# A change to a kernel

A Trainium2 kernel in raw Bass. Each change is traced through the code before it is run; then its result is given, and at the end why.

## The inputs

From the reference program:

~~~python
D_MODEL = 1024
BATCH = 1
SEQ = 256
DEPTH = 1
NORM_EPS = 1e-5
GLA_HEADS = 4
GLA_DK = 128
GLA_DV = 256
GLA_GATE_RANK = 16
GLA_TAU = 16.0
GLA_CHUNK = 64
SWA_Q_HEADS = 16
SWA_KV_HEADS = 2
SWA_GROUP = SWA_Q_HEADS // SWA_KV_HEADS
SWA_HEAD_DIM = 64
SWA_WINDOW = 128
ROPE_THETA = 10000.0
N_EXPERTS = 32
TOP_K = 4
D_FF = D_MODEL
SWIGLU_LIMIT = 7.0
SWIGLU_ALPHA = 1.702
MOE_BLOCK = 256
SPLIT_SIZES = (
    GLA_HEADS * GLA_DK,
    GLA_HEADS * GLA_DK,
    GLA_HEADS * GLA_DV,
    GLA_HEADS * GLA_DV,
    GLA_GATE_RANK,
    SWA_Q_HEADS * SWA_HEAD_DIM,
    SWA_KV_HEADS * SWA_HEAD_DIM,
    SWA_KV_HEADS * SWA_HEAD_DIM,
    D_MODEL,
    D_MODEL,
)
D_IN = sum(SPLIT_SIZES)
kernel_name = "hybrid_gla_swa_sink_moe"
_drawn_inputs = setup_inputs
def setup_inputs(seed: int = 0) -> dict:
    key = jax.random.key(seed)
    ks = jax.random.split(key, 20)
    f32 = jnp.float32
    L = DEPTH
    def nrm(k, shape, scale):
        return jax.random.normal(k, shape, f32) * scale
    return {
        "x": nrm(ks[0], (BATCH, SEQ, D_MODEL), 1.0),
        "g_mix": 1.0 + nrm(ks[1], (L, D_MODEL), 0.02),
        "w_in": nrm(ks[2], (L, D_MODEL, D_IN), D_MODEL ** -0.5),
        "b_in": nrm(ks[3], (L, D_IN), 0.02),
        "w_gla_gate": nrm(ks[4], (L, GLA_GATE_RANK, GLA_HEADS * GLA_DK), GLA_GATE_RANK ** -0.5),
        "b_gla_gate": nrm(ks[5], (L, GLA_HEADS * GLA_DK), 0.5),
        "g_gla_head": 1.0 + nrm(ks[6], (L, GLA_DV), 0.02),
        "w_gla_out": nrm(ks[7], (L, GLA_HEADS * GLA_DV, D_MODEL), (GLA_HEADS * GLA_DV) ** -0.5),
        "sinks": nrm(ks[8], (L, SWA_Q_HEADS), 1.0),
        "w_swa_out": nrm(ks[9], (L, SWA_Q_HEADS * SWA_HEAD_DIM, D_MODEL), (SWA_Q_HEADS * SWA_HEAD_DIM) ** -0.5),
        "w_out": nrm(ks[10], (L, D_MODEL, D_MODEL), D_MODEL ** -0.5),
        "g_ffn": 1.0 + nrm(ks[11], (L, D_MODEL), 0.02),
        "w_router": nrm(ks[12], (L, D_MODEL, N_EXPERTS), D_MODEL ** -0.5),
        "b_router": nrm(ks[13], (L, N_EXPERTS), 0.01),
        "w_e1": nrm(ks[14], (L, N_EXPERTS, D_MODEL, 2 * D_FF), D_MODEL ** -0.5),
        "b_e1": nrm(ks[15], (L, N_EXPERTS, 2 * D_FF), 0.01),
        "w_e2": nrm(ks[16], (L, N_EXPERTS, D_FF, D_MODEL), D_FF ** -0.5),
        "b_e2": nrm(ks[17], (L, N_EXPERTS, D_MODEL), 0.01),
        "g_final": 1.0 + nrm(ks[18], (D_MODEL,), 0.02),
    }
def setup_inputs(seed=0):
    import zlib
    import numpy as np
    out = dict(_drawn_inputs(seed))
    spreads = {}
    factors = {'g_gla_head': 3.36, 'sinks': 3.502, 'b_e1': 8.0, 'b_e2': 8.0, 'g_final': 2.907}
    for name, (base, spread) in spreads.items():
        noise = np.random.default_rng([zlib.crc32(name.encode()), seed]).standard_normal(out[name].shape)
        drawn = base * np.exp(spread * noise) if base else spread * noise
        out[name] = __import__('jax').numpy.asarray(drawn.astype(out[name].dtype))
    for name, factor in factors.items():
        out[name] = (out[name] * factor).astype(out[name].dtype)
    return out
~~~

## The kernel

This version passes the check below. Parts that the changes do not touch are left out, as marked.

~~~python
from contextlib import ExitStack
import numpy as np
import concourse.bass as bass
from concourse import mybir
ALU = mybir.AluOpType
ACT = mybir.ActivationFunctionType
F32 = mybir.dt.float32
F32R = mybir.dt.float32r
BF16 = mybir.dt.bfloat16
U32 = mybir.dt.uint32
I32 = mybir.dt.int32
AX_X = mybir.AxisListType.X
P = 128
D = 1024
SEQ = 256
TT = SEQ // P
KT = D // P
# ... lines 18 to 23 left out
QH, HD = 16, 64
KVW = 256
HALF = HD // 2
QSCALE = HD ** -0.5
# ... lines 28 to 30 left out
NE = 32
TOPK = 4
SLOTS = 64
PASSES = SEQ // SLOTS
LIMIT = 7.0
ALPHA = 1.702
FT = D // P
BW = 512
NSLOT = 16
SLOTW = 2048
RING0 = 10
W_SLOTS = [1, 2, 4, 6, 8]
H_SLOTS = [3, 5, 7, 9]
HTL_SLOT = 0
CHW = 2 * SLOTW
NCHUNK = NSLOT // 2
CH1, CH2 = 4, 2
# ... lines 48 to 53 stand in the diff
NU = 2 * NB
KH = KT // 2
GATES_DONE = 2 * (BLOCKS.index("gb1") + 1)
SKVW = 384
TOKEN_MAJOR = {"sq0", "sq1", "skv", "gv0", "gv1", "gr0", "gr1", "wo0", "wo1"}
BIAS_ROWS = ["sq0", "sq1", "skv", "gv0", "gv1", "gr0", "gr1"]
NPJ = 3
# ... lines 61 to 64 left out
T_ID = 0
# ... lines 66 to 72 left out
T_THR = T_IOTA + SLOTS
T_HOT = T_THR + PASSES
NTAB = T_HOT + NE
def tables():
# ... lines 77 to 89 left out
    t[:, T_IOTA:T_IOTA + SLOTS] = np.arange(SLOTS)[None, :]
    t[:, T_THR:T_THR + PASSES] = np.arange(PASSES)[None, :] * SLOTS
# ... lines 92 to 94 left out
def program(nc, x, wblk, wskv, wgate, cv, rows, brow, tab, wrout, be1, be2, gfin, wexp, out):
    with ExitStack() as ctx:
        def sb(name, shape, dt=F32):
            return ctx.enter_context(nc.sbuf_tensor(name, shape, dt))
        def sem(name):
            return ctx.enter_context(nc.semaphore(name))
        shapes = {"HT": [P, KT, SEQ], "GV": [P, TT, D], "GR": [P, TT, D], "SQ": [P, TT, D], "SQR": [P, TT, D]}
        with ExitStack() as rounded:
            slots_R = [rounded.enter_context(nc.sbuf_tensor(f"slot{n}_R", [P, SLOTW], F32R)) for n in range(NSLOT)]
# ... lines 104 to 118 stand in the diff
        CV = sb("CV", [P, NCV])
        ROW = sb("ROW", [P, NROW])
        TAB = sb("TAB", [P, NTAB])
        WR = sb("WR", [P, KT, NE])
        BE1 = sb("BE1", [3 * NE, 2 * D], BF16)
        SM = sb("SM", [P, 168])
        NBI = sb("NBI", [P, 1], I32)
        tail = [RING0 * SLOTW]
        def in_tail(n):
            tail[0] += n
            assert tail[0] <= NSLOT * SLOTW
# ... lines 130 to 135 left out
        ident = TAB[:, T_ID:T_ID + P]
# ... lines 137 to 158 left out
        S_CNT, S_CMP, S_NP = small(152, 1), small(153, PASSES), small(157, 1)
        IDX = [sb(f"IDX{i}", [P, 8], U32) for i in range(TT)]
        RSR, DIAG = SIG[:, 0:SEQ], SIG[:, BW:BW + SEQ]
        def feature(t):
            return t[:].rearrange("p i d -> p (i d)").rearrange("p (k t) -> p k t", k=KT)
        def slot(s, rounded=False):
            return slots_R[s][:] if rounded else ring[:, s * SLOTW:(s + 1) * SLOTW]
        HTL, HTL_R = (slot(HTL_SLOT, r).rearrange("p (k t) -> p k t", k=KT) for r in (False, True))
# ... lines 167 to 171 left out
        HTf = HT[:].rearrange("p k t -> p (k t)")
        xn = GV
        xnT = HT
        GRf = GR[:].rearrange("p i d -> p (i d)")
        RK = GRf[:, 0:TT * 129].rearrange("p (i e) -> p i e", i=TT)
        GT_ = GRf[:, 264:264 + TT * NE].rearrange("p (i e) -> p i e", i=TT)
        LG = GRf[:, 328:328 + TT * NE].rearrange("p (i e) -> p i e", i=TT)
        MK = GRf[:, 392:392 + TT * NE].rearrange("p (i e) -> p i e", i=TT)
# ... lines 180 to 186 stand in the diff
        SQRf = SQR[:].rearrange("p i d -> p (i d)")
        SQf = SQ[:].rearrange("p i d -> p (i d)")
        XP = [a.bitcast(BF16).rearrange("p (i d) -> p i d", i=TT)
              for a in (SQRf[:, 0:D], SQRf[:, D:2 * D], GRf[:, D:2 * D])]
        REST = SQf.rearrange("p (i d) -> p i d", i=TT)
        XT = SQf[:, 0:512].rearrange("p (k c) -> p k c", k=KT)
        GLU, LIN, SGM = SQf[:, 512:1024], SQf[:, 1024:1536], SQf[:, 1536:2048]
        PTf = PTG[:].rearrange("p h b t -> p (h b t)")
        AT = PTf[:, 0:512]
        Y = PTf[:, 512:1024]
        SELG = PTf[:, 1024:1280].rearrange("p (i r c) -> p i r c", i=TT, r=2)
        SEL = PTf[:, 1280:1344].bitcast(BF16).rearrange("p (i c) -> p i c", i=TT)
        SELE = PTf[0:3 * NE, 1344:1376].bitcast(BF16)
        KDf = KD[:].rearrange("p i d -> p (i d)")
        KTf = KTT[:].rearrange("p g t -> p (g t)")
        MIX = [SIG[:, 0:BW], SIG[:, BW:D], KVf, KDf]
        GB = [PTf[:, 0:BW], PTf[:, BW:D], PTf[:, D:D + BW], KTf]
        SELT = BRW[:, 0, 0:SEQ]
        OUTB = GV
        PS = ctx.enter_context(nc.psum_tensor("PS", [P, 8, 512], F32))
        def bk(b, w=512, p=P):
            return PS[0:p, b, 0:w]
        x_in, ident_in, tab_in, cv_in, row_in = sem("x_in"), sem("ident_in"), sem("tab_in"), sem("cv_in"), sem("row_in")
        wg_in, wr_in, be1_in, be2_in, gfin_in = sem("wg_in"), sem("wr_in"), sem("be1_in"), sem("be2_in"), sem("gfin_in")
        unit_in = [sem(f"unit_in{q}") for q in range(len(W_SLOTS))]
        hi_ready = sem("hi_ready")
        lo_v, lo_p = sem("lo_v"), sem("lo_p")
        first_used = sem("first_used")
        bias_in = [sem(f"bias_in{q}") for q in range(2)]
        pj_full = [sem(f"pj_full{b}") for b in range(NPJ)]
        pj_free = [sem(f"pj_free{b}") for b in range(NPJ)]
        ssq0, var0, sd0 = sem("ssq0"), sem("var0"), sem("sd0")
        diag_ready, rsr_full, xt_full, ht_raw, ht_hi, ht_ready = (
            sem("diag_ready"), sem("rsr_full"), sem("xt_full"), sem("ht_raw"), sem("ht_hi"), sem("ht_ready"))
        lr_full, lr_ready, z_full, z_ready = sem("lr_full"), sem("lr_ready"), sem("z_full"), sem("z_ready")
        qrot_ready, qt_full, qt_ready = sem("qrot_ready"), sem("qt_full"), sem("qt_ready")
        krot_ready, kt_full, kt_ready = sem("krot_ready"), sem("kt_full"), sem("kt_ready")
        gate_neg, gate_sp, decay_in, decay_out = sem("gate_neg"), sem("gate_sp"), sem("decay_in"), sem("decay_out")
        gla_ops, gla_sc, gla_pt, gla_o, gla_sq, gla_var, gla_sd, gla_oa = (
            sem("gla_ops"), sem("gla_sc"), sem("gla_pt"), sem("gla_o"), sem("gla_sq"), sem("gla_var"), sem("gla_sd"), sem("gla_oa"))
        gla_zero = sem("gla_zero")
        gr_sig, gr_ready = sem("gr_sig"), sem("gr_ready")
        oat_full, oat_hi, oat_lo = sem("oat_full"), sem("oat_hi"), sem("oat_lo")
        obt_full, obt_hi, obt_lo = sem("obt_full"), sem("obt_hi"), sem("obt_lo")
        sw_s, sw_masked, sw_max, sw_exp = sem("sw_s"), sem("sw_masked"), sem("sw_max"), sem("sw_exp")
        sw_t, sw_ptA, sw_ptV, sw_o, sw_out = sem("sw_t"), sem("sw_ptA"), sem("sw_ptV"), sem("sw_o"), sem("sw_out")
        x_in1, lg_read = sem("x_in1"), sem("lg_read")
        rsf, xg_ready, out_a = sem("rsf"), sem("xg_ready"), sem("out_a")
        ht_lo_p, gr_half, be2_ready, ssqh, rp1, rp2 = (
            sem("ht_lo_p"), sem("gr_half"), sem("be2_ready"), sem("ssqh"), sem("rp1"), sem("rp2"))
        mix_ready, mix_hi, mix_lo = sem("mix_ready"), sem("mix_hi"), sem("mix_lo")
        ssq1, var1, sd1, xn_ready, xnT_full, xnT_ready, lg_full = (
            sem("ssq1"), sem("var1"), sem("sd1"), sem("xn_ready"), sem("xnT_full"), sem("xnT_ready"), sem("lg_full"))
# ... lines 240 to 245 stand in the diff
        y_ready, at_full, at_ready = sem("y_ready"), sem("at_full"), sem("at_ready")
        selg_ready, selT_full, selT_a, selT_b = sem("selg_ready"), sem("selT_full"), sem("selT_a"), sem("selT_b")
        sele_ready, xp1, rest1, xp2, xp3, be1_ready = (
            sem("sele_ready"), sem("xp1"), sem("rest1"), sem("xp2"), sem("xp3"), sem("be1_ready"))
        moe_done, xf_ready, ssqf, varf, sdf, out_ready, out_done = (
            sem("moe_done"), sem("xf_ready"), sem("ssqf"), sem("varf"), sem("sdf"), sem("out_ready"), sem("out_done"))
        scattered = sem("scattered")
        qt_cp, selg_raw, lin_ready = sem("qt_cp"), sem("selg_raw"), sem("lin_ready")
        dve_step, act_step = sem("dve_step"), sem("act_step")
# ... lines 255 to 261 left out
        def unit_width(u):
            return KH * (SKVW if BLOCKS[u // 2] == "skv" else BW)
# ... lines 264 to 266 left out
            n = sum(by_pool(m) == by_pool(u) for m in range(u + 1))
            eng.wait_ge(lo_p if by_pool(u) else lo_v, n + by_pool(u))
            if u == 0:
                eng.wait_ge(lo_p, 1)
        def landed(eng, u):
            fills = sum(w_slot(n) == w_slot(u) for n in range(u + 1))
            eng.wait_ge(unit_in[w_slot(u)], 16 * fills)
# ... lines 274 to 279 stand in the diff
            elif BLOCKS[u // 2] == "skv":
                eng.wait_ge(lr_full, 1)
            else:
                eng.wait_ge(pj_full[u % NPJ], u // NPJ + 1)
        def evacuated(eng, u):
            eng.wait_ge(pj_free[u % NPJ], u // NPJ + 1)
        @block.sync
        def _(sp):
            for i in range(TT):
                sp.dma_start(X[:, i, :], x[i * P:(i + 1) * P, :]).then_inc((x_in, x_in1)[i], 16)
            def bias(n):
                sp.dma_start(BRW[:, n % 2, :], brow[n:n + 1, :].partition_broadcast(P)).then_inc(bias_in[n % 2], 16)
            def first_chunk(c):
                s, dst = slot_of(c)
                if c == 0:
                    sp.wait_ge(gla_o, GH)
                    sp.wait_ge(sw_out, NGRP)
                if EARLY <= c < NCHUNK:
                    for n in (2 * s, 2 * s + 1):
                        if n in W_SLOTS:
# ... lines 300 to 307 stand in the diff
                if u >= len(W_SLOTS):
                    multiplied(sp, u - len(W_SLOTS))
                if BLOCKS[u // 2] == "skv":
                    sp.dma_start(w_unit(u), wskv[u % 2]).then_inc(unit_in[w_slot(u)], 16)
                else:
                    sp.dma_start(w_unit(u), wblk[u - 2 * (u >= 6)]).then_inc(unit_in[w_slot(u)], 16)
                if u == 0:
                    sp.dma_start(TAB[:, T_SWA:NTAB], tab[:, T_SWA:NTAB]).then_inc(tab_in, 16)
                if u in (1, 2):
                    bias(u - 1)
                for n in range(2, len(BIAS_ROWS)):
                    last = BLOCKS.index(BIAS_ROWS[n - 2])
                    if u == 2 * last + 7:
                        evacuated(sp, 2 * last)
                        evacuated(sp, 2 * last + 1)
                        bias(n)
                if u >= GATES_DONE + 2 and (u - GATES_DONE) % 2 == 0 and early < EARLY:
                    first_chunk(early)
                    early += 1
# ... lines 327 to 337 stand in the diff
            passes = sp.value_load(NBI[0:1, 0:1], min_val=1, max_val=PASSES)
            with sp.If(passes > 1):
                with sp.Fori(1, passes) as b:
                    with sp.Fori(0, NE // UNROLL) as i:
                        load_body(b * (NE // UNROLL) + i, i * UNROLL)
            for i in range(TT):
                sp.wait_ge(out_ready, i + 1)
                sp.dma_start(out[i * P:(i + 1) * P, BW:D], OUTB[:, i, BW:D]).then_inc(out_done, 16)
                if i == 0:
                    sp.wait_ge(out_a, 1)
                    sp.dma_start(out[0:P, 0:BW], OUTB[:, 0, 0:BW]).then_inc(out_done, 16)
            sp.wait_ge(out_done, 2 * 16 * TT)
        @block.gpsimd
        def _(pool):
# ... lines 352 to 356 left out
            pool.dma_start(ROW[:], rows.partition_broadcast(P)).then_inc(row_in, 16)
            pool.dma_start(WG[0:RANK, :], wgate).then_inc(wg_in, 16)
            pool.dma_start(WR[:], wrout).then_inc(wr_in, 16)
            def gr_finish(u):
                n, m = (u - 14) // 2, u % 2
                part = GR[:, m, n * BW:(n + 1) * BW]
                pool.wait_ge(gr_sig, u - 13)
                nc.gpsimd.tensor_tensor(part, part, SIG[:, m * BW:(m + 1) * BW], ALU.mult).then_inc(gr_half, 1)
# ... lines 365 to 368 left out
            for u in range(NU):
# ... lines 370 to 374 left out
                    pool.wait_ge(row_in, 16)
                if u in (19, 20):
                    gr_finish(u - 5)
                if u == 21:
                    gr_finish(16)
                    gr_finish(17)
                if u == 27:
# ... lines 382 to 393 stand in the diff
            pe.wait_ge(ident_in, 16)
            pe.wait_ge(x_in, 16)
            pe.wait_ge(x_in1, 16)
            for a in range(4):
                for q in range(4):
                    k, i = 2 * a + q // 2, q % 2
                    last = nc.tensor.transpose(PS[:, 4 + a, q * P:(q + 1) * P], X[:, i, k * P:(k + 1) * P], ident)
                last.then_inc(xt_full, 1)
                if a == 1:
                    pe.wait_ge(diag_ready, TT)
                    for i in range(TT):
                        last = mm(PS[:, 3, i * P:(i + 1) * P], TAB[:, T_ONE:T_ONE + P], DIAG[:, i * P:(i + 1) * P],
# ... lines 406 to 414 left out
            def dense(i, hooks={}):
# ... lines 416 to 418 left out
                w = KVW if name == "skv" else BW
                width = SKVW if name == "skv" else BW
                banks = []
                for kh in range(2):
# ... lines 423 to 425 left out
                    if name[:2] == "wo":
                        pe.wait_ge(mix_lo, 2 * (kh + 1))
                    def chain(dst, left, right):
                        for k in range(KH):
                            for a, b in ((0, 0), (1, 0), (0, 1)):
                                last = mm(dst, left(k, a), right(k, b), start=(kh == 0 and k == 0 and a + b == 0 and first),
                                          stop=(kh == 1 and k == KH - 1 and b == 1), skip_group_check=True)
                        return last
                    for half in range(2):
# ... lines 435 to 437 left out
                        first = True
                        if token:
                            last = chain(bk(b, w), lambda k, p: src[p][:, KH * kh + k, half * P:(half + 1) * P],
                                         lambda k, p: ws[p][:, k * width:k * width + w])
                        else:
                            for f in range(2):
                                first = f == 0
# ... lines 445 to 449 left out
                        elif half == 1 and name != "skv":
                            last.then_inc(first_used, 1)
                        if half == 1 and name == "skv":
                            first = True
                            last = chain(PS[:, 3, 0:SEQ], lambda k, p: ws[p][:, k * width + KVW:(k + 1) * width],
# ... lines 455 to 458 left out
            def transpose16(get_src, full):
                for a in range(4):
                    for q in range(4):
                        k, i = 2 * a + q // 2, q % 2
                        last = nc.tensor.transpose(PS[:, 4 + a, q * P:(q + 1) * P], get_src(i, k), ident)
                    last.then_inc(full, 1)
            def first_block():
                banks = [pj_bank(), pj_bank()]
                for u in range(2):
                    for a, b in ((0, 0), (1, 0), (0, 1)):
# ... lines 469 to 471 left out
                        elif a:
# ... lines 473 to 531 left out
            def values(n):
# ... lines 533 to 538 left out
                for hh in range(HG):
                    for st in range(i + 1):
                        last = mm(PS[:, 3, hh * HD:(hh + 1) * HD], PTS[:, n % 2, hh, st * P:(st + 1) * P],
                                  KVRAW[:, st, P + kv * HD:P + (kv + 1) * HD], start=(st == 0), stop=(st == i))
# ... lines 543 to 560 left out
            def gla_scores():
# ... lines 562 to 564 left out
                for h in range(GH):
                    w0, w1, w2 = (w[:, h * SEQ:(h + 1) * SEQ] for w in (W0, W1, W2))
                    gq, gk = GQT[:, h * SEQ:(h + 1) * SEQ], GKT[:, h * SEQ:(h + 1) * SEQ]
                    mm(PS[:, 4 + h, 0:P], w0[:, 0:P], w0[:, P:SEQ], start=True, stop=True)
                    for i in range(TT):
                        c = P + i * P
                        t0 = i * P
                        mm(PS[0:64, 4 + h, c:c + 64], w1[:, t0:t0 + 64], w1[:, t0 + 64:t0 + 128], start=True, stop=True)
                        for q in range(2):
                            s0 = t0 + 64 * q
                            mm(PS[64 * q:64 * q + 32, 4 + h, c + 64:c + 96], w2[:, s0:s0 + 32], w2[:, s0 + 32:s0 + 64],
                               start=True, stop=True)
                        for q in range(4):
                            s0 = t0 + 32 * q
                            last = mm(PS[32 * q:32 * q + 32, 4 + h, c + 96:c + 128], gk[:, s0:s0 + 32], gq[:, s0:s0 + 32],
                                      start=True, stop=True)
                last.then_inc(gla_sc, 1)
            def gla_output():
# ... lines 583 to 585 left out
                for h in range(GH):
                    v = slice(h * GDV, (h + 1) * GDV)
                    mm(PS[:, 4 + h, 0:GDV], PTG[:, h, 1, :], GV[:, 0, v], start=True, stop=True)
                    mm(PS[:, 4 + h, GDV:2 * GDV], PTG[:, h, 0, :], GV[:, 0, v], start=True, stop=False)
                    last = mm(PS[:, 4 + h, GDV:2 * GDV], PTG[:, h, 2, :], GV[:, 1, v], start=False, stop=True)
# ... lines 591 to 602 left out
            def new_x_t(n):
                for i in range(TT):
                    evacuated(pe, 2 * (NB - 2 + n) + i)
                    for k in range(KH * n, KH * (n + 1)):
                        q = 2 * (k % 2) + i
                        last = nc.tensor.transpose(PS[:, 4 + k // 2, q * P:(q + 1) * P], X[:, i, k * P:(k + 1) * P], ident)
                        if i == TT - 1 and k % 2 == 1:
                            last.then_inc(xnT_full, 1)
            def logits(n):
                if n == 0:
                    pe.wait_ge(xnT_ready, 2)
                for k in range(KH * n, KH * (n + 1)):
                    if k % 2 == 0:
                        pe.wait_ge(xnT_ready, k // 2 + 1)
                    for i in range(TT):
                        last = mm(PS[:, 4 + i, 0:NE], xnT[:, k, i * P:(i + 1) * P], WR[:, k, :],
                                  start=(k == 0), stop=(k == KT - 1))
                return last
# ... lines 621 to 627 stand in the diff
            residual(1, 0)
            tri, ones = TAB[:, T_TRI:T_TRI + P], TAB[:, T_ONE:T_ONE + P]
            pe.wait_ge(mask_ready, 1)
            mm(PS[:, 4, 0:NE], tri, MK[:, 0, :], start=True, stop=True)
            mm(PS[:, 4, NE:2 * NE], tri, MK[:, 1, :], start=True, stop=False)
            mm(PS[:, 4, NE:2 * NE], ones, MK[:, 0, :], start=False, stop=True)
# ... lines 634 to 640 stand in the diff
                        last = mm(PS[:, 7, k * SLOTS:(k + 1) * SLOTS], XP[n // TT][:, n % TT, k * P:(k + 1) * P],
                                  SEL[:, n % TT, :], start=(n == 0), stop=(n == 3 * TT - 1))
                last.then_inc(xg_full, 1)
            def scatter(i):
                for n in range(2):
                    rows = slice(n * SLOTS, (n + 1) * SLOTS)
                    last = mm(bk(2 * i + n), SELT[rows, i * P:(i + 1) * P], Y[rows, :],
                              start=False, stop=True, skip_group_check=True)
                return last
            def both_halves(b, lhsT, rhs, start, stop):
                for g in range(2):
                    last = mm(PS[g * SLOTS:(g + 1) * SLOTS, b, :], lhsT, rhs[:, g * 512:(g + 1) * 512],
                              start=start, stop=stop)
                return last
            pe.wait_ge(xp3, 1)
            pe.wait_ge(rp2, 1)
            pe.wait_ge(sel_ready, 1)
# ... lines 658 to 714 stand in the diff
            pe.wait_ge(selT_b, total + 1)
            for i in range(TT):
                scatter(i).then_inc(moe_done, 1)
        @block.scalar
        def _(act):
            fn = nc.scalar.activation
            steps = [0]
            def link(ins):
                steps[0] += 1
                ins.then_inc(act_step, 1)
                act.wait_ge(act_step, steps[0])
# ... lines 726 to 738 left out
            for i in range(TT):
                act.wait_ge((x_in, x_in1)[i], 16)
                fn(SQ[:, i, :], X[:, i, :], ACT.Square, accum_out=S_SS[:, i:i + 1]).then_inc(ssq0, 1)
# ... lines 742 to 754 left out
            def feature_major(i, dst, c, func):
                for half in range(2):
                    u = 2 * i + half
                    act.wait_ge(pj_full[u % NPJ], u // NPJ + 1)
                    for f in range(2):
                        n = 2 * half + f
                        last = fn(dst[half][:, f * SEQ:(f + 1) * SEQ], PS[:, u % NPJ, f * SEQ:(f + 1) * SEQ], func,
# ... lines 762 to 769 left out
            link(fn(W1, W0, ACT.Exp))
            fn(W1, W1, ACT.Ln, bias=1.0).then_inc(gate_sp, 1)
            feature_major(3, [GQT[:, c * BW:(c + 1) * BW] for c in range(2)], C_BQ, ACT.Identity)
            split(11)
            split(12)
            feature_major(4, [GKT[:, c * BW:(c + 1) * BW] for c in range(2)], C_BK, ACT.Identity)
# ... lines 776 to 792 left out
            def gr_sigmoid(u):
# ... lines 794 to 797 left out
                fn(SIG[:, m * BW:(m + 1) * BW], GR[:, m, n * BW:(n + 1) * BW], ACT.Sigmoid).then_inc(gr_sig, 1)
# ... lines 799 to 822 left out
            def high_t(dst, full, done):
                for a in range(4):
                    act.wait_ge(full, a + 1)
                    fn(dst[:, 2 * a:2 * a + 2, :], PS[:, 4 + a, :].rearrange("p (k t) -> p k t", k=2), ACT.Copy).then_inc(done, 1)
# ... lines 827 to 859 left out
            for u in range(2 * NB - 4, 2 * NB):
                n, i = (u - 2 * NB + 4) // 2, u % 2
                evacuated(act, u)
                fn(SQ[:, i, n * BW:(n + 1) * BW], X[:, i, n * BW:(n + 1) * BW], ACT.Square,
                   accum_out=S_SQ[:, 2 * i + n:2 * i + n + 1]).then_inc(ssq1, 1)
            act.wait_ge(var1, 1)
            fn(S_SD, S_VAR, ACT.Sqrt).then_inc(sd1, 1)
            for n, i in enumerate((1, 0)):
                act.wait_ge(xn_ready, n + 1)
                fn(XP[0][:, i, :], xn[:, i, :], ACT.Copy).then_inc(xp1, 1)
            act.wait_ge(rp1, 1)
            fn(XP[1][:, 1, :], REST[:, 1, :], ACT.Copy).then_inc(xp2, 1)
            act.wait_ge(rest1, 1)
            fn(XP[1][:, 0, :], REST[:, 0, :], ACT.Copy).then_inc(xp2, 1)
            for i in range(TT):
                act.wait_ge(top_ready, i + 1)
                fn(S_EG[i], S_V8[i][:, 0:TOPK], ACT.Exp, bias=S_NV[i], accum_out=S_ES4[i]).then_inc(eg_ready, 1)
            act.wait_ge(np_ready, 1)
            passes = act.value_load(NBI[0:1, 0:1], min_val=1, max_val=PASSES)
            with act.Fori(0, passes) as b:
                with act.Fori(0, NE) as e:
# ... lines 881 to 883 left out
                    act.wait_ge(at_full, done + 1)
                    fn(AT, bk(4), ACT.Copy).then_inc(at_ready, 1)
                    act.wait_ge(selT_full, done + 1)
                    act.wait_ge(scattered, done + 1)
                    fn(SELT[0:SLOTS, :], PS[0:SLOTS, 5, 0:SEQ], ACT.Copy).then_inc(selT_a, 1)
                    act.wait_ge(chunk_used, done * CH + CH)
                    fn(Y, bk(6), ACT.Copy).then_inc(y_ready, 1)
# ... lines 891 to 899 left out
            def first_half(i):
                act.wait_ge(rsf, i + 1)
                act.wait_ge(xg_ready, 2 * i + 1)
                fn(OUTB[:, i, 0:BW], X[:, i, 0:BW], ACT.Copy, scale=S_RS[:, i:i + 1]).then_inc(out_a, 1)
# ... lines 904 to 910 left out
            act.dma_start(out[P:2 * P, 0:BW], OUTB[:, 1, 0:BW]).then_inc(out_done, 16)
        @block.vector
        def _(dve):
            v = nc.vector
            steps = [0]
            def link(ins):
                steps[0] += 1
                ins.then_inc(dve_step, 1)
                dve.wait_ge(dve_step, steps[0])
# ... lines 920 to 929 left out
            for i in range(TT):
                v.tensor_scalar(DIAG[:, i * P:(i + 1) * P], ident, S_RS[:, i:i + 1], None, ALU.mult).then_inc(diag_ready, 1)
# ... lines 932 to 964 left out
            def token_major(u, dst, w, done=None):
# ... lines 966 to 969 left out
                v.tensor_tensor(dst, bk(u % NPJ, w), BRW[:, n % 2, 0:w], ALU.add).then_inc(pj_free[u % NPJ], 1)
# ... lines 971 to 1057 left out
            v.tensor_copy(KTT[:].rearrange("p g t -> p (g t)"), bk(3)).then_inc(kt_ready, 1)
# ... lines 1059 to 1098 left out
            for n in range(NGRP + 2):
                u = 10 + n
                evac = u % 2 == 1 and u < 18
                if evac:
                    dst, c = (GV, (u - 10) // 2 * BW) if u < 14 else (GR, (u - 14) // 2 * BW)
# ... lines 1104 to 1156 left out
            for i in (13, 14):
                for half in range(2):
# ... lines 1159 to 1161 left out
                    v.tensor_tensor(MIX[c], bk(u % NPJ), MIX[c], ALU.mult).then_inc(pj_free[u % NPJ], 1)
                biases(i - 13)
                rest(2 * i + 6)
            def mix_rest(c):
                dve.wait_ge(mix_hi, c + 1)
                v.tensor_tensor(MIX2[1][:, 2 * c:2 * c + 2, :].rearrange("p k t -> p (k t)"), MIX[c],
                                MIX2[0][:, 2 * c:2 * c + 2, :].bitcast(F32).rearrange("p k t -> p (k t)"),
                                ALU.subtract).then_inc(mix_lo, 1)
            for i in (15, 16):
                for half in range(2):
# ... lines 1172 to 1174 left out
                    v.tensor_tensor(GB[c], bk(u % NPJ), GB[c], ALU.mult).then_inc(pj_free[u % NPJ], 1)
# ... lines 1176 to 1179 left out
                if i == 15:
                    biases(2)
                    v.memset(Y, 0.0).then_inc(y_ready, 1)
                    rest(36)
            v.memset(SELT[0:SLOTS, :], 0.0).then_inc(selT_a, 1)
            v.memset(SELT[SLOTS:P, :], 0.0).then_inc(selT_b, 1)
            gffn = col(C_GFFN, KT)
            for i in (17, 18):
                for m in range(TT):
                    u = 2 * i + m
                    xs = X[:, m, (i - 17) * BW:(i - 16) * BW]
                    dve.wait_ge(pj_full[u % NPJ], u // NPJ + 1)
                    v.tensor_tensor(xs, bk(u % NPJ), xs, ALU.add).then_inc(pj_free[u % NPJ], 1)
                if i == 18:
                    dve.wait_ge(ssq1, 2 * TT)
                    link(v.tensor_reduce(S_SS, S_SQ.rearrange("p (i n) -> p i n", i=TT), AX_X, ALU.add))
                    v.tensor_scalar(S_VAR, S_SS, 1.0 / D, EPS, ALU.mult, ALU.add).then_inc(var1, 1)
# ... lines 1197 to 1201 left out
            link(v.reciprocal(S_RS, S_SD))
            def norm(i):
                v.tensor_scalar(xn[:, i, :], X[:, i, :], S_RS[:, i:i + 1], None, ALU.mult).then_inc(xn_ready, 1)
            norm(1)
            dve.wait_ge(lg_full, 1)
# ... lines 1207 to 1214 left out
            link(last)
# ... lines 1216 to 1218 left out
            link(last)
            for i in range(TT):
                last = v.tensor_copy(S_IF[i], IDX[i][:])
            link(last)
            top = [P, TT, TOPK, NE]
            experts = TAB[:, T_IOTA:T_IOTA + NE].unsqueeze(1).unsqueeze(1).broadcast_to(top)
            indices = SM[:, 114:114 + 8 * TT].rearrange("p (i k) -> p i k", i=TT)[:, :, 0:TOPK]
            link(v.tensor_tensor(OH, experts, indices.unsqueeze(3).broadcast_to(top), ALU.is_equal))
            v.tensor_reduce(MK, OH.rearrange("p i k e -> p i e k"), AX_X, ALU.add).then_inc(mask_ready, 1)
            dve.wait_ge(xp1, 2)
            v.tensor_tensor(REST[:, 0, :], xn[:, 0, :], XP[0][:, 0, :], ALU.subtract).then_inc(rest1, 1)
            dve.wait_ge(mask_ready, 1)
            link(v.tensor_scalar(BIG, MK, -1e6, 1e6, ALU.mult, ALU.add))
            dve.wait_ge(rank_full, 1)
            link(v.tensor_tensor(RK[:, :, 0:NE], BIG, PS[:, 4, 0:TT * NE].rearrange("p (i e) -> p i e", i=TT), ALU.add))
            iota = TAB[:, T_IOTA:T_IOTA + SLOTS].unsqueeze(1).broadcast_to([P, TT, SLOTS])
            iota2 = TAB[:, T_IOTA:T_IOTA + SLOTS].unsqueeze(1).unsqueeze(1).broadcast_to([P, TT, 2, SLOTS])
            def spread(a):
                return a.broadcast_to([P, a.shape[1], SLOTS])
            def spread2(a):
                return a.unsqueeze(3).broadcast_to([P, TT, 2, SLOTS])
            def hot(a):
                return TAB[0:3 * NE, a].broadcast_to([3 * NE, SLOTS])
            v.tensor_tensor(SEL, iota, spread(RK[:, :, 0:1]), ALU.is_equal).then_inc(sel_ready, 1)
            v.tensor_copy(SELE, hot(slice(T_HOT, T_HOT + 1))).then_inc(sele_ready, 1)
            dve.wait_ge(xp2, 2)
            v.tensor_tensor(XP[2][:, 0, :], REST[:, 0, :], XP[1][:, 0, :], ALU.subtract).then_inc(xp3, 1)
            v.memset(RK[:, :, PASSES * NE:PASSES * NE + 1], 1e6)
# ... lines 1247 to 1253 stand in the diff
            x_bank = PS[:, 7, :].rearrange("p (k c) -> p k c", k=KT)
            dve.wait_ge(xg_full, 1)
            v.tensor_tensor(XT, x_bank, spread(gffn.unsqueeze(2)), ALU.mult).then_inc(xt_ready, 1)
            dve.wait_ge(eg_ready, TT)
            for i in range(TT):
                last = v.reciprocal(S_RG[i], S_ES4[i])
            link(last)
            for i in range(TT):
                last = v.tensor_scalar(S_GT[i], S_EG[i], S_RG[i], None, ALU.mult)
            link(last)
            gates = SM[:, 144:144 + 4 * TT].rearrange("p (i k) -> p i k", i=TT)
            link(v.tensor_tensor(OG, OH, gates.unsqueeze(3).broadcast_to(top), ALU.mult))
            link(v.tensor_reduce(GT_, OG.rearrange("p i k e -> p i e k"), AX_X, ALU.add))
            dve.wait_ge(xp3, 1)
            dve.wait_ge(rp2, 1)
            v.memset(LIN, 0.0).then_inc(act_ready, 1)
            dve.wait_ge(np_ready, 1)
            passes = dve.value_load(NBI[0:1, 0:1], min_val=1, max_val=PASSES)
            with dve.Fori(0, passes) as b:
                with dve.Fori(0, NE) as e:
                    done = b * NE + e
                    dve.wait_ge(chunk_used, done * CH + 1)
                    v.tensor_tensor(SEL, iota, spread(RK[:, :, bass.ds(done + 1, 1)]), ALU.is_equal).then_inc(sel_ready, 1)
                    v.tensor_tensor(SELG, iota2, spread2(RK[:, :, bass.ds(done, 1)]), ALU.is_equal).then_inc(selg_raw, 1)
                    v.tensor_copy(SELE, hot(bass.ds(T_HOT + (e + 1) % NE, 1))).then_inc(sele_ready, 1)
                    dve.wait_ge(selg_raw, done + 1)
                    v.tensor_tensor(SELG, SELG, spread2(GT_[:, :, bass.ds(e, 1)]), ALU.mult).then_inc(selg_ready, 1)
                    dve.wait_ge(chunk_used, done * CH + CH1)
                    dve.wait_ge(act_ready, done + 1)
                    v.tensor_scalar(GLU, bk(4), LIMIT, None, ALU.min).then_inc(glu_ready, 1)
                    v.tensor_scalar(LIN, bk(5), -LIMIT, LIMIT, ALU.max, ALU.min).then_inc(u_read, 1)
                    dve.wait_ge(glu_ready, done + 1)
                    dve.wait_ge(u_read, done + 1)
                    v.scalar_tensor_tensor(LIN, LIN, 1.0, GLU, ALU.add, ALU.mult).then_inc(lin_ready, 1)
                    dve.wait_ge(lin_ready, done + 1)
                    dve.wait_ge(sgm_ready, done + 1)
                    v.tensor_tensor(LIN, LIN, SGM, ALU.mult).then_inc(act_ready, 1)
                    dve.wait_ge(xg_full, done + 2)
                    v.tensor_tensor(XT, x_bank, spread(gffn.unsqueeze(2)), ALU.mult).then_inc(xt_ready, 1)
                    dve.wait_ge(selT_full, done + 1)
                    dve.wait_ge(scattered, done + 1)
                    v.tensor_copy(SELT[SLOTS:P, :], PS[SLOTS:P, 5, 0:SEQ]).then_inc(selT_b, 1)
            dve.wait_ge(gfin_in, 16)
            for i in range(TT):
                dve.wait_ge(moe_done, i + 1)
                for n in range(2):
                    dve.wait_ge(ssqf, 2 * i + max(n, i) + 1)
                    if n == 1 - i:
                        link(v.tensor_tensor(S_SS[:, i:i + 1], S_SQ[:, 2 * i:2 * i + 1], S_SQ[:, 2 * i + 1:2 * i + 2], ALU.add))
                        v.tensor_scalar(S_VAR[:, i:i + 1], S_SS[:, i:i + 1], 1.0 / D, EPS, ALU.mult, ALU.add).then_inc(varf, 1)
                    v.tensor_tensor(X[:, i, n * BW:(n + 1) * BW], bk(2 * i + n), SIG[:, n * BW:(n + 1) * BW],
# ... lines 1305 to 1309 left out
                v.tensor_scalar(OUTB[:, i, BW:D], X[:, i, BW:D], S_RS[:, i:i + 1], None, ALU.mult).then_inc(out_ready, 1)
def kernel(**inputs):
# ... lines 1312 to 1314 left out
    x = f["x"].reshape(SEQ, D)
# ... lines 1316 to 1324 left out
    def columns(name):
        if name[:2] in ("gl", "sw", "wo"):
            w = f[{"gl": "w_gla_out", "sw": "w_swa_out", "wo": "w_out"}[name[:2]]][0]
            n = int(name[-1]) * BW
            return w[:, n:n + BW]
        n = at[name[:2]] + (int(name[2]) * BW if len(name) > 2 else 0)
        return w_in[:, n:n + BW]
# ... lines 1332 to 1375 left out
~~~

## The check

Each version is built for the chip and then run in the instruction-level simulator with its race detector on. The run must end, and the outputs must be finite and agree with the reference within bounds. A version can fail by a data race, a semaphore race, a deadlock, NaN or inf, wrong values, a read of memory that it has not written, or a refusal by the build. The simulator fills memory that was never written with NaN and refuses most reads of bytes that still belong to an earlier tile. The race detector takes semaphore waits and drains, with what follows from them, as order. Queue order serves between TensorE's matmuls and transposes, except in the row-tile case below; on another engine it does not order a compute instruction's write after an earlier compute instruction's read, whatever the distance. It also counts as data races, when nothing orders them, two engines on one PSUM bank and 32-partition quadrant, reads included; two matmuls from different row tiles of one tiling mode into one bank and quadrant; and two Pool instructions in which different Q7 cores both read or both write the same 16 partitions, the cores being counted from each operand's start partition. A wait on an engine's compute instruction covers its earlier compute instructions. Most reads of SBUF or PSUM bytes last written under another tensor's name are refused, padding included.

## Change 1, to the kernel above

~~~diff
--- before.py
+++ after.py
@@ -48,6 +48,8 @@
 CH = CH1 + CH2
 UNROLL = 4
 EARLY = (NSLOT - RING0) // 2
+EXTRA = 2
+HELD = NCHUNK + EXTRA
 BLOCKS = ["sq0", "sq1", "skv", "gq", "gk", "gv0", "gv1", "gr0", "gr1", "ga0", "ga1", "gb0", "gb1",
           "glao0", "glao1", "swao0", "swao1", "wo0", "wo1"]
 NB = len(BLOCKS)
@@ -104,15 +106,17 @@
             HT_R, GV_R, GR_R, SQ_R, SQR_R = [
                 rounded.enter_context(nc.sbuf_tensor(name + "_R", shape, F32R)) for name, shape in shapes.items()]
         ring = sb("ring", [P, NSLOT * SLOTW])
-        HT = sb("HT", shapes["HT"])
-        GV = sb("GV", shapes["GV"])
+        EXT0 = sb("EXT0", [P, CHW])
+        HT = EXT0[:, 0:SLOTW].rearrange("p (k t) -> p k t", k=KT)
+        GV = EXT0[:, SLOTW:CHW].rearrange("p (i d) -> p i d", i=TT)
         GR = sb("GR", shapes["GR"])
         SQ = sb("SQ", shapes["SQ"])
         SQR = sb("SQR", shapes["SQR"])
-        X = sb("X", [P, TT, D])
-        SIG = sb("SIG", [P, D])
-        KVRAW = sb("KVRAW", [P, TT, KVW])
-        KD = sb("KD", [P, TT, 4 * HD])
+        EXT1 = sb("EXT1", [P, CHW])
+        X = EXT1[:, 0:SLOTW].rearrange("p (i d) -> p i d", i=TT)
+        SIG = EXT1[:, SLOTW:SLOTW + D]
+        KVRAW = EXT1[:, SLOTW + D:SLOTW + D + TT * KVW].rearrange("p (i d) -> p i d", i=TT)
+        KD = EXT1[:, CHW - TT * 4 * HD:CHW].rearrange("p (i d) -> p i d", i=TT)
         KTT = sb("KTT", [P, 2, SEQ])
         PTG = sb("PTG", [P, GH, 3, P])
         BRW = sb("BRW", [P, 2, BW])
@@ -180,7 +184,7 @@
         OH = GRf[:, 456:456 + TT * TOPK * NE].rearrange("p (i k e) -> p i k e", i=TT, k=TOPK)
         BIG = GRf[:, 712:712 + TT * NE].rearrange("p (i e) -> p i e", i=TT)
         KVf = KVRAW[:].rearrange("p i d -> p (i d)")
-        OG = KVf[:, 0:TT * TOPK * NE].rearrange("p (i k e) -> p i k e", i=TT, k=TOPK)
+        OG = OH
         BE1R = HTf[0:NE, :]
         BE2R = HTf[NE:2 * NE, 0:D].rearrange("p (g w) -> p g w", g=2)
         BE2 = BRW[0:3 * NE, :, SEQ:2 * SEQ].bitcast(BF16)
@@ -240,6 +244,8 @@
         top_ready, eg_ready, mask_ready, rank_full, gat_ready, gatT_full, gatT_ready, np_ready = (
             sem("top_ready"), sem("eg_ready"), sem("mask_ready"), sem("rank_full"), sem("gat_ready"), sem("gatT_full"), sem("gatT_ready"), sem("np_ready"))
         slot_in = [sem(f"slot_in{s}") for s in range(NCHUNK)]
+        ext_in = [sem(f"ext_in{n}") for n in range(EXTRA)]
+        resid_done, cnt_read = sem("resid_done"), sem("cnt_read")
         chunk_used = sem("chunk_used")
         sel_ready, xg_full, xt_ready = sem("sel_ready"), sem("xg_full"), sem("xt_ready")
         u_read, glu_ready, sgm_ready, act_ready = sem("u_read"), sem("glu_ready"), sem("sgm_ready"), sem("act_ready")
@@ -274,6 +280,8 @@
         def slot_of(c):
             s = (RING0 // 2 + c) % NCHUNK
             return s, ring[:, s * CHW:(s + 1) * CHW]
+        def refill(c):
+            return slot_of(c - EXTRA)
         def multiplied(eng, u):
             if u % 2 == 0:
                 eng.wait_ge(first_used, u // 2 + 1)
@@ -300,8 +308,6 @@
                             multiplied(sp, NU - len(W_SLOTS) + W_SLOTS.index(n))
                         elif n in H_SLOTS:
                             multiplied(sp, NU - len(H_SLOTS) + H_SLOTS.index(n))
-                if c >= NCHUNK:
-                    sp.wait_ge(chunk_used, c - NCHUNK + 1)
                 sp.dma_start(dst, wexp[c]).then_inc(slot_in[s], 16)
             early = 0
             for u in range(NU):
@@ -327,11 +333,23 @@
             assert early == EARLY
             def load_body(turn, e0):
                 for c in range(UNROLL * CH):
-                    s, dst = slot_of(c)
+                    s, dst = refill(c)
                     sp.wait_ge(chunk_used, turn * (UNROLL * CH) + c - NCHUNK + 1)
                     sp.dma_start(dst, wexp[e0 * CH + c]).then_inc(slot_in[s], 16)
-            for c in range(EARLY, UNROLL * CH):
+            for c in range(EARLY, NCHUNK):
                 first_chunk(c)
+            sp.wait_ge(lg_full, 1)
+            sp.wait_ge(xp1, 2)
+            sp.wait_ge(rest1, 1)
+            sp.wait_ge(rp1, 1)
+            sp.dma_start(EXT0[:], wexp[NCHUNK]).then_inc(ext_in[0], 16)
+            sp.wait_ge(resid_done, 1)
+            sp.wait_ge(ssq1, 2 * TT)
+            sp.dma_start(EXT1[:], wexp[NCHUNK + 1]).then_inc(ext_in[1], 16)
+            for c in range(HELD, UNROLL * CH):
+                s, dst = refill(c)
+                sp.wait_ge(chunk_used, c - (HELD if c < HELD + NCHUNK else NCHUNK) + 1)
+                sp.dma_start(dst, wexp[c]).then_inc(slot_in[s], 16)
             with sp.Fori(1, NE // UNROLL) as i:
                 load_body(i, i * UNROLL)
             sp.wait_ge(np_ready, 1)
@@ -382,12 +400,12 @@
                     multiplied(pool, GATES_DONE - 1)
                     pool.dma_start(BE1R, be1).then_inc(be1_in, 16)
                     pool.dma_start(BE2R, be2.rearrange("e (g w) -> e g w", g=2)).then_inc(be2_in, 16)
-            pool.wait_ge(mix_lo, 4)
-            pool.dma_start(SIG[:], gfin.partition_broadcast(P)).then_inc(gfin_in, 16)
             pool.wait_ge(xp1, 1)
             nc.gpsimd.tensor_tensor(REST[:, 1, :], xn[:, 1, :], XP[0][:, 1, :], ALU.subtract).then_inc(rp1, 1)
             pool.wait_ge(xp2, 1)
             nc.gpsimd.tensor_tensor(XP[2][:, 1, :], REST[:, 1, :], XP[1][:, 1, :], ALU.subtract).then_inc(rp2, 1)
+            pool.wait_ge(chunk_used, HELD)
+            pool.dma_start(SIG[:], gfin.partition_broadcast(P)).then_inc(gfin_in, 16)
         @block.tensor
         def _(pe):
             mm = nc.tensor.matmul
@@ -621,7 +639,7 @@
             pe.wait_ge(wr_in, 16)
             dense(NB - 1, {(0, 1): [lambda: new_x_t(0)], (1, 0): [lambda: logits(0)]})
             def residual(i, n):
-                mm(bk(2 * i + n), ident, X[:, i, n * BW:(n + 1) * BW], start=True, stop=True, skip_group_check=True)
+                return mm(bk(2 * i + n), ident, X[:, i, n * BW:(n + 1) * BW], start=True, stop=True, skip_group_check=True)
             new_x_t(1)
             residual(0, 0)
             logits(1).then_inc(lg_full, 1)
@@ -634,7 +652,7 @@
             mm(PS[:, 4, 2 * NE:3 * NE], ones, MK[:, 0, :], start=True, stop=False)
             mm(PS[:, 4, 2 * NE:3 * NE], ones, MK[:, 1, :], start=False, stop=True).then_inc(rank_full, 1)
             residual(0, 1)
-            residual(1, 1)
+            residual(1, 1).then_inc(resid_done, 1)
             def gather():
                 for k in range(KT):
                     for n in range(3 * TT):
@@ -658,57 +676,68 @@
             gather()
             pe.wait_ge(be1_ready, 1)
             pe.wait_ge(be2_ready, 1)
+            pe.wait_ge(cnt_read, 1)
+            def expert(turn, j):
+                e = turn * UNROLL + j
+                first = isinstance(turn, int)
+                def chunk(c):
+                    n = j * CH + c
+                    s, data = slot_of(n) if first and n < NCHUNK else refill(n)
+                    if first and n < NCHUNK:
+                        pe.wait_ge(slot_in[s], 16)
+                    elif first and n < HELD:
+                        pe.wait_ge(ext_in[n - NCHUNK], 16)
+                        data = (EXT0, EXT1)[n - NCHUNK][:]
+                    else:
+                        pe.wait_ge(slot_in[s], turn * 48 + 16 * ((n - EXTRA) // NCHUNK + 1))
+                    return data
+                pe.wait_ge(sele_ready, e + 1)
+                pe.wait_ge(selT_a, e + 1)
+                pe.wait_ge(selT_b, e + 1)
+                for n in range(2):
+                    both_halves(4 + n, SELE, BE1[:, n * D:(n + 1) * D], True, False)
+                pe.wait_ge(xt_ready, e + 1)
+                for c in range(CH1):
+                    w = chunk(c)
+                    for kk in range(2):
+                        k = 2 * c + kk
+                        for n in range(2):
+                            last = both_halves(4 + n, XT[:, k, :], w[:, (2 * kk + n) * D:(2 * kk + n + 1) * D],
+                                               False, k == KT - 1)
+                    if c == 0:
+                        pe.wait_ge(y_ready, e + 1)
+                        for g in range(2):
+                            last = mm(PS[g * SLOTS:(g + 1) * SLOTS, 6, :], SELE, BE2[:, g, :], start=True, stop=False)
+                    last.then_inc(chunk_used, 1)
+                pe.wait_ge(sel_ready, e + 2)
+                gather()
+                pe.wait_ge(selg_ready, e + 1)
+                pe.wait_ge(u_read, e + 1)
+                for i in range(TT):
+                    last = nc.tensor.transpose(PS[:, 5, i * P:(i + 1) * P], SELG[:, i], ident)
+                last.then_inc(selT_full, 1)
+                scatter(0)
+                pe.wait_ge(act_ready, e + 2)
+                for q in range(4):
+                    last = nc.tensor.transpose(PS[:, 4, q * P:(q + 1) * P], LIN[:, q * P:(q + 1) * P], ident)
+                last.then_inc(at_full, 1)
+                scatter(1).then_inc(scattered, 1)
+                pe.wait_ge(at_ready, e + 1)
+                for c in range(CH2):
+                    w = chunk(CH1 + c)
+                    for kk in range(4):
+                        f = 4 * c + kk
+                        o = (2 * (f % 4) + f // 4) * SLOTS
+                        last = both_halves(6, AT[:, o:o + SLOTS], w[:, kk * D:(kk + 1) * D],
+                                           False, f == FT - 1)
+                    last.then_inc(chunk_used, 1)
+            for j in range(UNROLL):
+                expert(0, j)
             pe.wait_ge(np_ready, 1)
             passes = pe.value_load(NBI[0:1, 0:1], min_val=1, max_val=PASSES)
-            with pe.Fori(0, passes) as b:
-                with pe.Fori(0, NE // UNROLL) as it:
-                    turn = b * (NE // UNROLL) + it
-                    for j in range(UNROLL):
-                        e = turn * UNROLL + j
-                        def chunk(c):
-                            s, data = slot_of(j * CH + c)
-                            pe.wait_ge(slot_in[s], turn * 48 + 16 * ((j * CH + c) // NCHUNK + 1))
-                            return data
-                        pe.wait_ge(sele_ready, e + 1)
-                        pe.wait_ge(selT_a, e + 1)
-                        pe.wait_ge(selT_b, e + 1)
-                        for n in range(2):
-                            both_halves(4 + n, SELE, BE1[:, n * D:(n + 1) * D], True, False)
-                        pe.wait_ge(xt_ready, e + 1)
-                        for c in range(CH1):
-                            w = chunk(c)
-                            for kk in range(2):
-                                k = 2 * c + kk
-                                for n in range(2):
-                                    last = both_halves(4 + n, XT[:, k, :], w[:, (2 * kk + n) * D:(2 * kk + n + 1) * D],
-                                                       False, k == KT - 1)
-                            if c == 0:
-                                pe.wait_ge(y_ready, e + 1)
-                                for g in range(2):
-                                    last = mm(PS[g * SLOTS:(g + 1) * SLOTS, 6, :], SELE, BE2[:, g, :], start=True, stop=False)
-                            last.then_inc(chunk_used, 1)
-                        pe.wait_ge(sel_ready, e + 2)
-                        gather()
-                        pe.wait_ge(selg_ready, e + 1)
-                        pe.wait_ge(u_read, e + 1)
-                        for i in range(TT):
-                            last = nc.tensor.transpose(PS[:, 5, i * P:(i + 1) * P], SELG[:, i], ident)
-                        last.then_inc(selT_full, 1)
-                        scatter(0)
-                        pe.wait_ge(act_ready, e + 2)
-                        for q in range(4):
-                            last = nc.tensor.transpose(PS[:, 4, q * P:(q + 1) * P], LIN[:, q * P:(q + 1) * P], ident)
-                        last.then_inc(at_full, 1)
-                        scatter(1).then_inc(scattered, 1)
-                        pe.wait_ge(at_ready, e + 1)
-                        for c in range(CH2):
-                            w = chunk(CH1 + c)
-                            for kk in range(4):
-                                f = 4 * c + kk
-                                o = (2 * (f % 4) + f // 4) * SLOTS
-                                last = both_halves(6, AT[:, o:o + SLOTS], w[:, kk * D:(kk + 1) * D],
-                                                   False, f == FT - 1)
-                            last.then_inc(chunk_used, 1)
+            with pe.Fori(1, passes * (NE // UNROLL)) as turn:
+                for j in range(UNROLL):
+                    expert(turn, j)
             total = passes * NE
             pe.wait_ge(y_ready, total + 1)
             pe.wait_ge(selT_a, total + 1)
@@ -1247,7 +1276,8 @@
             for b in range(1, PASSES):
                 last = v.tensor_scalar(RK[:, :, b * NE:(b + 1) * NE], RK[:, :, 0:NE], float(-b * SLOTS), None, ALU.add)
             link(last)
-            link(v.tensor_reduce(S_CNT, PS[:, 4, 2 * NE:3 * NE], AX_X, ALU.max))
+            v.tensor_reduce(S_CNT, PS[:, 4, 2 * NE:3 * NE], AX_X, ALU.max).then_inc(cnt_read, 1)
+            dve.wait_ge(cnt_read, 1)
             link(v.tensor_scalar(S_CMP, TAB[:, T_THR:T_THR + PASSES], S_CNT, None, ALU.is_lt))
             link(v.tensor_reduce(S_NP, S_CMP, AX_X, ALU.add))
             v.tensor_copy(NBI[:], S_NP).then_inc(np_ready, 1)
~~~

### Trace

1. The hunks in order:
 - Constants: `EXTRA = 2`, `HELD = 10`.
 - Buffers: HT and GV become views of `EXT0` [P, 4096]; X, SIG, KVRAW and KD become views of `EXT1`.
 - `OG = OH` replaces a view of KVRAW.
 - New semaphores: `ext_in` (two), `resid_done`, `cnt_read`. New `refill(c) = slot_of(c - EXTRA)`.
 - SP: the `c >= NCHUNK` wait is removed; prefill stops at 8; EXT0 and EXT1 loads are added; refills run from 10 to 23; `load_body` uses `refill`.
 - Pool: the gfin load moves behind `chunk_used >= HELD`.
 - PE: `residual` returns its matmul and `resid_done` is added; the expert body becomes a function, four experts ahead of the `np_ready` wait, then a flat loop of turns.
 - DVE: the S_CNT reduce increments `cnt_read`.

2. Layout. HT 2048 + GV 2048 = 4096 = CHW. X 2048 + SIG 1024 + KVRAW 512 + KD 512 = 4096, and KD starts at CHW - 512 = 3584, exactly where KVRAW ends. The tensors were allocated in this order before, so the total and the addresses do not grow. The `_R` tensors keep their order slots, HT, GV, GR, SQ, SQR, so HT_R and GV_R still lie over the two halves of EXT0. The printed uses (`HT[:].rearrange`, `X[:, i, ...]`) are legal on views.

3. Slot arithmetic. Does a refill overwrite an unread chunk?
 - Chunks 0 to 7 go to slots 5,6,7,0,1,2,3,4.
 - c=10: `slot_of(8)` is slot 5, last holding chunk 0; wait `chunk_used >= 1`.
 - c=17: `slot_of(15)` is slot 4, holding chunk 7; wait 8.
 - c=18: slot 5 held chunk 10; wait 18-8+1 = 11.
 - c=23: slot 2 held chunk 15; wait 16.
 - turn 1, c=0 (chunk 24): `slot_of(-2)` is slot 3, held chunk 16; wait 24-8+1 = 17.
 - turn 7, c=23 (chunk 191): held chunk 183; wait 168+23-7 = 184.
 Every count is the one that releases the previous occupant.

4. PE counts.
 - n<8 waits 16. n=8 and 9 wait `ext_in[0]` and `ext_in[1]` and read EXT0 and EXT1.
 - n=10: 16*(8//8+1) = 32, the second fill of slot 5. n=18: 48. n=23: 16*(21//8+1) = 48.
 - turn 1, n=0: 48 + 16*((-2)//8+1) = 48; slot 3 by then has chunks 6, 16 and 24, three fills. n=2: 64, slot 5's fourth (0, 10, 18, 26). n=23: 96.
 - turn 7, n=23: 336+48 = 384 = 16*24; chunk 191 is slot 2's fill number 189//8+1 = 24.
 A fill is issued only after PE has used the last one, so two DMAs never share a slot's count in flight, the danger the Trainium skill's DMA page describes. A second pass begins at turn 8 with the same formula, and SP passes `b * 8 + i`.

5. EXT0 over HT and GV. Who still reads them? HT holds xnT, read by `logits`; `logits(1).then_inc(lg_full, 1)` is the last reader and PE waits follow its earlier matmuls. GV holds xn, with three printed readers: ACT's `XP[0]` copies (`xp1` 2), DVE's REST row 0 (`rest1`), Pool's REST row 1 (`rp1`). SP waits for all four. The xn writers are covered because ACT waits `xn_ready` 1 and 2 before its copies. BE1R and BE2R lie in HT before xnT overwrites it.

6. EXT1 over X, SIG, KVRAW and KD. Is some X read uncovered? ACT Square: `ssq1 >= 4`, four increments. PE transposes and residuals: `residual(1, 1)` is the last, carrying `resid_done`. DVE `norm` reads of X: covered by `xp1` 2, awaited earlier on the same queue. MIX (SIG, KVRAW, KD) is read up to `mix_lo`, which PE awaits to 4 in the wo blocks ahead of `resid_done`. The OG use of KVRAW would collide with this load, but OG has moved to OH.

7. OG in place. `v.tensor_tensor(OG, OH, ...)` now writes its own input with an identical pattern, element by element. OH's other printed reader, the MK reduce, is covered by the DVE wait on `mask_ready`. OH spans GRf 456 to 712; BIG begins at 712 and XP[2] at 1024, so nothing else is damaged. The following reduce is behind `link`.

8. gfin. It overwrites SIG inside EXT1. Chunk 9 is expert 1's c=3; its increment is number 10, attached to the last matmul that reads that chunk. So `chunk_used >= 10` orders the load after PE's reads, and PE had awaited `ext_in[1]`, so the EXT1 write is ordered too. DVE reads SIG only after `gfin_in`. Pool's rp1 and rp2 precede this wait, so they are not delayed.

9. First experts before `np_ready`. Formerly that wait ordered bank 4's start=True matmuls after DVE's reads. Now `cnt_read` is attached to the S_CNT reduce, the last printed DVE read of the rank columns; the RK add precedes it on DVE, and a wait covers earlier ones. Could bank 5's logits still be being read? `mask_ready`, awaited by PE earlier, follows the top-k chain that takes them. Bank 6's earlier transposes were read before the logits, through `xnT_ready`. The DVE line after the reduce waits `cnt_read`, replacing `link`, so S_CNT is not read stale.

10. Deadlock. Expert 0 needs `xt_ready` 1, given by DVE after `xg_full`, and `sel_ready` 2 and `act_ready` 2, given inside the DVE loop, which needs only NBI. NBI is computed without PE after `rank_full`. ACT's loop also needs only `np_ready`. SP's EXT waits depend on PE's dense work, ACT, DVE and Pool, none of which awaits a chunk at that point. Chunk 10's refill needs use 1, which needs no later chunk. No cycle.

11. Loop form. `Fori(1, passes * 8)` gives turns 1 to 8*passes-1; with turn 0 unrolled, e runs to 32*passes-1, matching `total`. `isinstance(turn, int)` must be false for the loop variable. Formerly `it` served only in expressions, as `turn` does now; its class is not printed. The printed semaphores come to about 150.

12. End. X and OUTB are rewritten only after `moe_done`, later than every read of EXT0 and EXT1. Lines 891 to 899 are left out, but what they follow is also behind the scatters.

13. Weighing. No fault was found. The riskiest access is the EXT1 load over X while several engines finish with it; `resid_done`, `ssq1` 4 and the earlier `xp1` 2 close it. What remains is view handling or loop typing in unseen lines. The forecast is a pass.

Verdict before the run: it passes the check (chance of passing: 85 in 100).

### Result

The version passed the check. It also gave the right result on a Trainium2 chip.

## Why change 1 passed

A near version failed with a data race:

~~~text
PsumBankConflict: PSUM bank conflict (core 0): PE WRITE(PS) and the earlier DVE READ(PS) both use PSUM bank 4, partitions 0-31, and nothing orders them: the earlier instruction is DVE instruction #275 and engine PE is only synchronized with DVE instructions through #270.
Prior Instruction I-4773 : DVE TensorReduce wait:S[dve_step]>=73 out=[dt.float32@SM_set+152:[[168, 128], [1, 1]]] in=[dt.float32@PS_set+2112:[[4096, 128], [1, 32]]] op=AluOpType.max axis=AxisListType.X  update:S[dve_step]++1
[cut]
~~~

From that version to this one:

~~~diff
--- before.py
+++ after.py
@@ -246,5 +246,5 @@
         slot_in = [sem(f"slot_in{s}") for s in range(NCHUNK)]
         ext_in = [sem(f"ext_in{n}") for n in range(EXTRA)]
-        resid_done = sem("resid_done")
+        resid_done, cnt_read = sem("resid_done"), sem("cnt_read")
         chunk_used = sem("chunk_used")
         sel_ready, xg_full, xt_ready = sem("sel_ready"), sem("xg_full"), sem("xt_ready")
@@ -677,4 +677,5 @@
             pe.wait_ge(be1_ready, 1)
             pe.wait_ge(be2_ready, 1)
+            pe.wait_ge(cnt_read, 1)
             def expert(turn, j):
                 e = turn * UNROLL + j
@@ -1276,5 +1277,6 @@
                 last = v.tensor_scalar(RK[:, :, b * NE:(b + 1) * NE], RK[:, :, 0:NE], float(-b * SLOTS), None, ALU.add)
             link(last)
-            link(v.tensor_reduce(S_CNT, PS[:, 4, 2 * NE:3 * NE], AX_X, ALU.max))
+            v.tensor_reduce(S_CNT, PS[:, 4, 2 * NE:3 * NE], AX_X, ALU.max).then_inc(cnt_read, 1)
+            dve.wait_ge(cnt_read, 1)
             link(v.tensor_scalar(S_CMP, TAB[:, T_THR:T_THR + PASSES], S_CNT, None, ALU.is_lt))
             link(v.tensor_reduce(S_NP, S_CMP, AX_X, ALU.add))
~~~

The easiest place to break is the start of expert 0. The old code ran `pe.wait_ge(np_ready, 1)` before any expert, and that wait also put PE behind DVE's read of the expert counts in bank 4. The change moves it after four experts, while expert 0 opens with `both_halves(4 + n, SELE, BE1[...], True, False)`, a write to banks 4 and 5.

The order is now kept by `.then_inc(cnt_read, 1)` on the S_CNT reduce and `pe.wait_ge(cnt_read, 1)` ahead of the experts.

The near version lacks that pair, and its message names the reduce: DVE #275 reads PS at 2112 = 4*512 + 64, bank 4, with PE synchronized only through #270. Counting back over the three `tensor_scalar` and the memset puts #270 at the `xp3` subtract, which PE awaits before `gather()`. `xt_ready` would cover the reduce, but PE awaits it after the bias matmuls. The PE write is likely that first bias matmul; the message does not identify it further.

The deciding rule, stated by the check, the message and the PSUM page, is that two engines may not touch one bank and quadrant unordered.

The new weight buffers hold too: EXT0 waits on `lg_full`, `xp1`, `rest1`, `rp1`; EXT1 on `resid_done` and `ssq1`; gfin on `chunk_used` 10.

The trace in hindsight. The forecast was right, and step 9 decided it: it saw what the old `np_ready` wait protected and that `cnt_read` replaces it.

Step 10 is false where it says the DVE loop "needs only NBI" and "ACT's loop also needs only np_ready". Inside, DVE waits on `chunk_used`, `xg_full`, `selT_full` and `scattered` among others, and ACT on `at_full`, `selT_full`, `scattered` and `chunk_used`. These come from PE work that can run, so no cycle follows.

The slot counts of steps 3 and 4 recount correctly. Step 9 on the logits reads, step 11 on the loop variable's class and step 12 on the final phase rested on left-out lines or a guess; the pass, with the correct chip run, settles them for this version.

To carry over. When a wait is moved later so that work can start sooner, list every earlier read it also ordered, such as the last PSUM bank read by another engine, and find the wait that now precedes the first write to that bank.
